# A change to a kernel

A Trainium2 kernel in Tile for eight cores. Each change is traced through the code before it is run; then its result is given, and at the end why.

## The inputs

From the reference program:

~~~python
D_MODEL = 2048
BATCH = 1
SEQ = 512
DEPTH = 1
CHUNK = 64
Q_BLOCK = 128
HEAD_DIM = 128
N_HEADS_DIFF = D_MODEL // 256
DIFF_QK_DIM = HEAD_DIM // 2
N_HEADS_FOX = D_MODEL // 256
WIDTH_DIFF = N_HEADS_DIFF * HEAD_DIM
WIDTH_FOX = N_HEADS_FOX * HEAD_DIM
D_IN_PROJ = 3 * WIDTH_DIFF + 3 * WIDTH_FOX + N_HEADS_FOX
D_FF = 4 * D_MODEL
EPS = 1e-6
OFF_QA = WIDTH_DIFF
OFF_KA = 2 * WIDTH_DIFF
OFF_VA = 3 * WIDTH_DIFF
OFF_QB = 3 * WIDTH_DIFF + WIDTH_FOX
OFF_KB = 3 * WIDTH_DIFF + 2 * WIDTH_FOX
OFF_VB = 3 * WIDTH_DIFF + 3 * WIDTH_FOX
kernel_name = "hybrid_diff_fox_gated_block"
_drawn_inputs = setup_float32
def setup_float32(seed: int = 0) -> dict:
    key = jax.random.key(0)
    ks = jax.random.split(key, 24)
    f32 = jnp.float32
    def dense(k, fan_in, fan_out):
        return jax.random.normal(k, (DEPTH, fan_in, fan_out), f32) * fan_in ** -0.5
    def gain(k, n):
        return 1.0 + 0.05 * jax.random.normal(k, (DEPTH, n), f32)
    def small(k, n, scale=0.01):
        return scale * jax.random.normal(k, (DEPTH, n), f32)
    return {
        "x": jax.random.normal(ks[0], (BATCH, SEQ, D_MODEL), f32),
        "norm_mix": gain(ks[1], D_MODEL),
        "w_in": dense(ks[2], D_MODEL, D_IN_PROJ),
        "b_forget": 2.0 + 0.5 * jax.random.normal(ks[3], (DEPTH, N_HEADS_FOX), f32),
        "qnorm_diff": gain(ks[4], DIFF_QK_DIM),
        "knorm_diff": gain(ks[5], DIFF_QK_DIM),
        "lambda_q1": small(ks[6], DIFF_QK_DIM, 0.1),
        "lambda_k1": small(ks[7], DIFF_QK_DIM, 0.1),
        "lambda_q2": small(ks[8], DIFF_QK_DIM, 0.1),
        "lambda_k2": small(ks[9], DIFF_QK_DIM, 0.1),
        "subln_diff": gain(ks[10], HEAD_DIM),
        "qnorm_fox": gain(ks[11], HEAD_DIM),
        "knorm_fox": gain(ks[12], HEAD_DIM),
        "w_branch_diff": dense(ks[13], WIDTH_DIFF, D_MODEL),
        "w_branch_fox": dense(ks[14], WIDTH_FOX, D_MODEL),
        "w_gate": dense(ks[15], D_MODEL, 2 * D_MODEL),
        "b_gate": small(ks[16], 2 * D_MODEL),
        "w_out": dense(ks[17], D_MODEL, D_MODEL),
        "norm_mlp": gain(ks[18], D_MODEL),
        "w_mlp_up": dense(ks[19], D_MODEL, D_FF),
        "w_mlp_down": dense(ks[20], D_FF, D_MODEL),
    }
def setup_float32(seed=0):
    import zlib
    import numpy as np
    out = dict(_drawn_inputs(seed))
    spreads = {}
    factors = {'qnorm_diff': 3.07,
     'lambda_q1': 132.872,
     'lambda_k2': 166.166,
     'qnorm_fox': 6.37,
     'knorm_fox': 7.322,
     'b_gate': 24.169,
     'lambda_k1': 4.879}
    for name, (base, spread) in spreads.items():
        noise = np.random.default_rng([zlib.crc32(name.encode()), seed]).standard_normal(out[name].shape)
        drawn = base * np.exp(spread * noise) if base else spread * noise
        out[name] = __import__('jax').numpy.asarray(drawn.astype(out[name].dtype))
    for name, factor in factors.items():
        out[name] = (out[name] * factor).astype(out[name].dtype)
    return out
def setup_inputs():
    return {k: jnp.asarray(v).astype(jnp.bfloat16) for k, v in setup_float32(0).items()}
~~~

## The kernel

This version passes the check below. Lines that stand in the diff are not repeated here, as marked.

~~~python
import heapq
from concourse import mybir
import concourse.bass as bass
from concourse.masks import make_identity
ALL = [list(range(8))]
BF = mybir.dt.bfloat16
F32 = mybir.dt.float32
ALU = mybir.AluOpType
AF = mybir.ActivationFunctionType
AX = mybir.AxisListType
EPS = 1e-6
NEG = -1.0e30
SYNC = mybir.DependencyInfo(mybir.DependencyClass.Sync, mybir.DependencyReason.DATA)
def input_shard_spec():
    c = ("core_a", "core_b", "hbm")
    return {
        "x": (None, None, c),
        "norm_mix": (None, c),
        "norm_mlp": (None, c),
        "w_branch_diff": (None, None, c),
        "w_branch_fox": (None, None, c),
        "w_out": (None, None, c),
        "w_mlp_up": (None, None, c),
        "w_mlp_down": (None, c, None),
    }
class Pipe:
    def __init__(self):
# ... lines 28 to 35 stand in the diff
            ready, _, gen = heapq.heappop(self.heap)
            self.now = max(self.now, ready)
            r = next(gen, None)
            if r is not None:
                self.now += r[0]
                self.add(gen, r[1])
    def mm(self, cost, fn):
        self.step(self.now)
        fn()
        self.now += cost
def kernel(tc, ins, outs):
    nc = tc.nc
    ET = mybir.EngineType
    with (
        tc.manual_schedule(engines={ET.PE, ET.DVE, ET.Activation, ET.Pool, ET.SP}),
        tc.sbuf_pool(name="big", bufs=1) as big,
        tc.sbuf_pool(name="cst", bufs=1) as cst,
        tc.sbuf_pool(name="wk", bufs=1) as wk,
        tc.psum_pool(name="ps", bufs=1) as ps,
    ):
        emit(tc, nc, ins, outs[0], big, cst, wk, ps)
def emit(tc, nc, ins, out, big, cst, wk, ps):
    V, A, P, T, S = nc.vector, nc.scalar, nc.gpsimd, nc.tensor, nc.sync
    def after(inst, earlier):
        tc.add_manual_dep(inst.ins, earlier.ins.name, SYNC, reason="load order")
    w_d = big.tile([128, 16, 385], BF, name="w_d", offset=0)
    w_f = big.tile([128, 16, 384], BF, name="w_f", offset=12320)
    wg = [big.tile([128, 16, 256], BF, name=f"wg{i}", offset=24608 + 8192 * i) for i in range(2)]
    hT = big.tile([128, 8, 2, 512], BF, name="hT", offset=40992)
    orv = [[big.tile([128, 8, 256], BF, name=f"orv{b}{h}", offset=57376 + 4096 * (2 * b + h)) for h in range(2)] for b in range(2)]
    mrv = [[big.tile([128, 8, 256], BF, name=f"mrv{h}{m}", offset=73760 + 4096 * (2 * h + m)) for m in range(2)] for h in range(2)]
    wb = big.tile([128, 16, 256], BF, name="wb", offset=90144)
    wo = big.tile([128, 16, 256], BF, name="wo", offset=98336)
    wu = big.tile([128, 16, 1024], BF, name="wu", offset=106528)
    def psa(nm):
        return ps.tile([128, 512], F32, name=nm, tag="a", bufs=4)
    def pstr(nm):
        return ps.tile([128, 1024], BF, name=nm, tag="tr", bufs=2)
    def pspv(nm):
        return ps.tile([128, 512], F32, name=nm, tag="pv", bufs=2)
    def gather(cc, sem, dst, src, pat="R p f -> S p R f"):
        inc = cc.remote_dma_broadcast_einops(dst, src, remote_sem=sem, repeat=pat)
        cc.wait_inc(sem, inc, acquire=[dst])
    xn = cst.tile([128, 4, 256], BF, name="xn")
    small = cst.tile([128, 2], BF, name="small")
    xsrc = ins["x"][0].rearrange("(t p) c -> p t c", p=128)
    A.dma_start(out=xn[:, 0:2, :], in_=xsrc[:, 0:2, :])
    A.dma_start(out=small[:], in_=ins["norm_mix"][0].rearrange("(k p) -> p k", p=128))
    A.dma_start(out=xn[:, 2:4, :], in_=xsrc[:, 2:4, :])
    pid = nc.sync.partition_id()
    pidv = nc.vector.partition_id()
    wgsrc = ins["w_gate"][0].rearrange("(k p) c -> p k c", p=128)
    def load_gate(b, k0, k1):
# ... lines 89 to 94 stand in the diff
    c1 = tc.collective(
        replica_groups=ALL,
        shared_outs=[ssr[:], hT[:]] + [o[:] for b in orv for o in b] + [m[:] for h in mrv for m in h],
        sems=13,
    )
    cc = c1.__enter__()
    sems = list(cc.sems)
    ones = cst.tile([128, 128], F32, name="ones")
    P.memset(ones[:], 1.0)
    onesb = cst.tile([128, 128], BF, name="onesb")
    P.memset(onesb[:], 1.0)
    expo = cst.tile([128, 4], F32, name="expo")
    P.memset(expo[:], -0.5)
    E = cst.tile([128, 512], F32, name="E")
    P.iota(E[:], pattern=[[1, 512]], base=-384, channel_multiplier=-1, allow_small_or_imprecise_dtypes=True)
    g1 = cst.tile([128, 2], F32, name="g1")
    V.tensor_copy(out=g1[:], in_=small[:])
    warm = psa("warm")
    def warmup(n):
        for _ in range(n):
            T.matmul(warm[:, 0:128], lhsT=ident[:], rhs=ident[:], start=True, stop=True)
    warmup(12)
    xT = cst.tile([128, 2, 512], BF, name="xT")
# ... lines 118 to 138 stand in the diff
    warmup(16)
    chain = []
    def load(o, i, depth=3):
        d = S.dma_start(out=o, in_=i)
        if len(chain) >= depth:
# ... lines 144 to 180 stand in the diff
        chain.append(d)
    load(wb[:, 0:8, :], ins["w_branch_diff"][0].rearrange("(k p) c -> p k c", p=128))
    load(wb[:, 8:16, :], ins["w_branch_fox"][0].rearrange("(k p) c -> p k c", p=128))
    wosrc = ins["w_out"][0].rearrange("(k p) c -> p k c", p=128)
    for k0 in (0, 8):
        load(wo[:, k0 : k0 + 8, :], wosrc[:, k0 : k0 + 8, :])
    wusrc = ins["w_mlp_up"][0].rearrange("(k p) c -> p k c", p=128)
    def load_up(k0):
        return load(wu[:, k0 : k0 + 2, :], wusrc[:, k0 : k0 + 2, :], depth=2)
    for k0 in range(0, 10, 2):
        load_up(k0)
    M = cst.tile([128, 128], BF, name="M")
    P.memset(M[:], 0.0)
    P.affine_select(out=M[:], in_=M[:], pattern=[[-1, 128]], compare_op=ALU.is_ge, fill=NEG, base=0, channel_multiplier=1)
    U = cst.tile([128, 128], F32, name="U")
    P.memset(U[:], -1.0)
    P.affine_select(out=U[:], in_=U[:], pattern=[[1, 128]], compare_op=ALU.is_ge, fill=0.0, base=0, channel_multiplier=-1)
    sl8 = cst.tile([128, 8], F32, name="sl8")
    for h in range(8):
        P.memset(sl8[:, h : h + 1], 2.0 ** -(h + 1))
    nsl = cst.tile([128, 1], F32, name="nsl")
    V.tensor_copy(out=nsl[:], in_=sl8[:, bass.ds(pidv, 1)])
    A.activation(out=E[:], in_=E[:], func=AF.Abs, scale=nsl[:])
    V.tensor_scalar(out=E[:], in0=E[:], scalar1=-1.0, scalar2=None, op0=ALU.mult)
    V.memset(E[0:64, 448:512], NEG)
    vx = cst.tile([128, 4], F32, name="vx")
    V.tensor_reduce(out=vx[:], in_=ssr[:].rearrange("p r t -> p t r"), axis=AX.X, op=ALU.add)
    V.tensor_scalar(out=vx[:], in0=vx[:], scalar1=1.0 / 2048, scalar2=EPS, op0=ALU.mult, op1=ALU.add)
    r1 = cst.tile([128, 4], F32, name="r1")
    P.tensor_tensor(out=r1[:], in0=vx[:], in1=expo[:], op=ALU.pow)
    evx = cst.tile([128, 4], F32, name="evx")
    V.tensor_scalar(out=evx[:], in0=vx[:], scalar1=EPS, scalar2=None, op0=ALU.mult)
    rhb = cst.tile([128, 4], BF, name="rhb")
# ... lines 214 to 220 stand in the diff
    gz = [cst.tile([128, 2, 2, 256], F32, name=f"gz{m}") for m in range(2)]
    def gate_evac(b, m, pg):
        V.tensor_tensor(out=gz[m][:, :, b, :], in0=pg[:].rearrange("p (h f) -> p h f", h=2), in1=R1[:].rearrange("p (h f) -> p h f", h=2), op=ALU.mult)
    pg = [psa(f"pgd{m}") for m in range(2)]
    for t in range(4):
        for k0, k1 in ((0, 8), (8, 16)) if t == 0 else ((0, 16),):
            for m in range(2):
                for k in range(k0, k1):
                    T.matmul(pg[m][:, t * 128 : (t + 1) * 128], lhsT=wg[0][:, k, m * 128 : (m + 1) * 128], rhs=hT[:, k // 2, k % 2, t * 128 : (t + 1) * 128], start=(k == 0), stop=(k == 15))
    pR = pspv("pR")
    for j in range(2):
        T.matmul(pR[:], lhsT=onesb[:], rhs=rd[:, j].rearrange("p t f -> p (t f)"), start=(j == 0), stop=(j == 1))
    A.copy(out=R1[:], in_=pR[:])
    for m in range(2):
        gate_evac(0, m, pg[m])
    sf = cst.tile([128, 12], F32, name="sf")
    V.tensor_copy(out=sf[:], in_=sm2[:])
    gq = cst.tile([128, 2], F32, name="gq")
    V.tensor_scalar(out=gq[:, 0:1], in0=sf[:, 0:1], scalar1=sf[:, 1:2], scalar2=64.0**-0.5, op0=ALU.mult, op1=ALU.mult)
    V.tensor_scalar(out=gq[:, 1:2], in0=sf[:, 2:3], scalar1=sf[:, 3:4], scalar2=128.0**-0.5, op0=ALU.mult, op1=ALU.mult)
    gsub = cst.tile([128, 1], F32, name="gsub")
    V.tensor_scalar(out=gsub[:], in0=sf[:, 4:5], scalar1=0.8, scalar2=None, op0=ALU.mult)
    hb = cst.tile([128, 4], F32, name="hb")
    V.tensor_scalar(out=hb[:], in0=sf[:, 8:12], scalar1=0.5, scalar2=None, op0=ALU.mult)
    lsum = cst.tile([128, 2], F32, name="lsum")
    ljunk = wk.tile([128, 64], F32, name="ljunk")
    for j in range(2):
        V.tensor_tensor_reduce(out=ljunk[:], in0=lamv[:, 2 * j, :], in1=lamv[:, 2 * j + 1, :], scale=1.0, scalar=0.0, op0=ALU.mult, op1=ALU.add, accum_out=lsum[:, j : j + 1])
    lexp = cst.tile([128, 2], F32, name="lexp")
    A.activation(out=lexp[:], in_=lsum[:], func=AF.Exp)
    neglam = cst.tile([128, 1], F32, name="neglam")
    V.tensor_scalar(out=neglam[:], in0=lexp[:, 1:2], scalar1=lexp[:, 0:1], scalar2=-0.2, op0=ALU.subtract, op1=ALU.add)
    kT = [cst.tile([128, 512], BF, name=f"kT{b}") for b in range(2)]
    vv = [[cst.tile([128, 128], BF, name=f"v{b}{t}") for t in range(4)] for b in range(2)]
    os_ = [[cst.tile([128, 256], BF, name=f"os{b}{h}") for h in range(2)] for b in range(2)]
    cb = cst.tile([128, 512], F32, name="cb")
    osem = {(b, h): sems.pop(0) for b in range(2) for h in range(2)}
    def softmax(lg, bias, n, p, s):
        nl = wk.tile([128, 512], F32, name="nl", bufs=3)
        nm = wk.tile([128, 1], F32, name="nm", bufs=3)
        V.tensor_tensor_reduce(out=nl[:, 0:n], in0=lg, in1=bias, scale=-1.0, scalar=3.0e38, op0=ALU.add, op1=ALU.min, accum_out=nm[:])
        A.activation(out=p, in_=nl[:, 0:n], func=AF.Exp, bias=nm[:], scale=-1.0, accum_out=s)
    y = cst.tile([128, 4], F32, name="y")
    cb_done = []
    def forget():
        ya = wk.tile([128, 4], F32, name="ya")
        A.activation(out=ya[:], in_=y[:], func=AF.Abs)
        A.activation(out=ya[:], in_=ya[:], func=AF.Exp, scale=-1.0)
        A.activation(out=ya[:], in_=ya[:], func=AF.Ln, bias=1.0)
        lf = wk.tile([128, 4], F32, name="lf")
        V.scalar_tensor_tensor(out=lf[:], in0=y[:], scalar=0.0, in1=ya[:], op0=ALU.min, op1=ALU.subtract)
        nx = wk.tile([128, 4], F32, name="nx")
        V.memset(nx[:, 0:1], 0.0)
        for t in range(1, 4):
            V.tensor_tensor(out=nx[:, t : t + 1], in0=nx[:, t - 1 : t], in1=lf[:, t - 1 : t], op=ALU.subtract)
# ... lines 276 to 287 stand in the diff
        sq = wk.tile([128, 256], F32, name="sq", bufs=2)
        A.activation(out=sq[:], in_=pq[:, 0:256], func=AF.Square, scale=float(w) ** -0.5)
        A.activation(out=vv[b][t][:], in_=pq[:, 256:384], func=AF.Copy, scale=r1[:, t : t + 1])
        if b == 0:
            V.tensor_scalar(out=y[:, t : t + 1], in0=pq[:, 384:385], scalar1=r1[:, t : t + 1], scalar2=sf[:, 5:6], op0=ALU.mult, op1=ALU.add)
        s4 = wk.tile([128, 4], F32, name="s4", bufs=2)
        V.tensor_reduce(out=s4[:, 0:ns], in_=sq[:].rearrange("p (s w) -> p s w", s=ns), axis=AX.X, op=ALU.add)
# ... lines 295 to 312 stand in the diff
            p = wk.tile([128, 2, 512], BF, name="p", bufs=2)
            for i in range(2):
# ... lines 315 to 334 stand in the diff
        pT = wk.tile([128, 512], BF, name="pT", bufs=2)
        if b == 0:
# ... lines 337 to 343 stand in the diff
        on = wk.tile([128, 128], BF, name="on", bufs=2)
        if b == 0:
            o2 = wk.tile([128, 128], F32, name="o2", bufs=2)
            so = wk.tile([128, 1], F32, name="so", bufs=2)
            A.activation(out=o2[:], in_=po[:, 0:128], func=AF.Square, scale=rc[:, 0:1], accum_out=so[:])
# ... lines 349 to 360 stand in the diff
        if b == 0:
# ... lines 362 to 368 stand in the diff
                d = load_up(k0)
# ... lines 370 to 375 stand in the diff
                if b == 0 or gf_done[m]:
                    tanh(b, m)
        tanhs_on.append(1)
    def tanh(b, m):
        g = gz[m][:, :, b, :]
        A.activation(out=g, in_=g, func=AF.Tanh, bias=hb[:, 2 * b + m : 2 * b + m + 1], scale=0.5)
    tanhs_on = []
    gf_done = [False, False]
    pipe = Pipe()
    for pair in range(2):
        pq = [psa(f"pqd{2 * pair + i}") for i in range(2)]
        for k in range(16):
            for i in range(2):
# ... lines 389 to 407 stand in the diff
    ms = [[wk.tile([128, 256], BF, name=f"ms{h}{m}") for m in range(2)] for h in range(2)]
    pb = {}
    def branch(h, m, b):
        if b == 0:
            pb[h, m] = psa(f"pb{h}{m}")
        for k in range(8):
            pipe.mm(131, lambda: T.matmul(pb[h, m][:, b * 256 : (b + 1) * 256], lhsT=wb[:, 8 * b + k, m * 128 : (m + 1) * 128], rhs=orv[b][h][:, k, :], start=(k == 0), stop=(k == 7)))
    for h in range(2):
        for m in range(2):
            branch(h, m, 0)
    pipe.step()
    for h in range(2):
        for m in range(2):
            branch(h, m, 1)
            gm = big.tile([128, 512], F32, name=f"gm{h}{m}", offset=32800 + 2048 * m)
            V.scalar_tensor_tensor(out=gm[:], in0=gz[m][:, h, :, :].rearrange("p b f -> p (b f)"), scalar=1.0, in1=pb[h, m][:], op0=ALU.add, op1=ALU.mult)
            V.tensor_tensor(out=ms[h][m][:], in0=gm[:, 0:256], in1=gm[:, 256:512], op=ALU.add)
            gather(cc, sems.pop(0), mrv[h][m][:], ms[h][m][:])
    c1.__exit__(None, None, None)
    xrv = [[big.tile([128, 8, 256], BF, name=f"xrv{h}{m}", offset=40992 + 4096 * (2 * h + m)) for m in range(2)] for h in range(2)]
    ssr2 = cst.tile([128, 8, 4], F32, name="ssr2")
    c2 = tc.collective(replica_groups=ALL, shared_outs=[x[:] for h in xrv for x in h] + [ssr2[:]], sems=5)
    cc = c2.__enter__()
    sems = list(cc.sems)
    x2T = cst.tile([128, 2, 512], BF, name="x2T")
    sq2 = big.tile([128, 2, 512], BF, name="sq2", offset=94240)
    xs = [[wk.tile([128, 256], BF, name=f"xs{h}{m}") for m in range(2)] for h in range(2)]
    for h in range(2):
        pw = [psa(f"pw{h}{m}") for m in range(2)]
        for mk in range(2):
            for m in range(2):
                for k in range(8):
                    T.matmul(pw[m][:, 0:256], lhsT=wo[:, 2 * k + mk, m * 128 : (m + 1) * 128], rhs=mrv[h][mk][:, k, :], start=(mk == 0 and k == 0), stop=(mk == 1 and k == 7))
        for m in range(2):
            po = pw[m]
            x2 = x2T[:, m, h * 256 : (h + 1) * 256]
            V.scalar_tensor_tensor(out=x2, in0=po[:, 0:256], scalar=0.5, in1=xT[:, m, h * 256 : (h + 1) * 256], op0=ALU.mult, op1=ALU.add)
            V.tensor_scalar(out=xs[h][m][:], in0=x2, scalar1=sf[:, 6 + m : 7 + m], scalar2=None, op0=ALU.mult)
            gather(cc, sems.pop(0), xrv[h][m][:], xs[h][m][:])
            A.activation(out=sq2[:, m, h * 256 : (h + 1) * 256], in_=x2, func=AF.Square)
    u = big.tile([128, 8, 512], BF, name="u", offset=32800)
# ... lines 449 to 455 stand in the diff
            pu = psa(f"pu{h}{mp}")
            for j in range(2):
                m = 2 * mp + j
                for mk in range(2):
                    for k in range(8):
                        mm = T.matmul(pu[:, j * 256 : (j + 1) * 256], lhsT=wu[:, 2 * k + mk, m * 128 : (m + 1) * 128], rhs=xrv[h][mk][:, k, :], start=(mk == 0 and k == 0), stop=(mk == 1 and k == 7))
            rl = big.tile([128, 2, 256], F32, name=f"rl{h}{mp}", offset=90144 + 2048 * (mp % 2))
            A.activation(out=rl[:], in_=pu[:].rearrange("p (j f) -> p j f", j=2), func=AF.Relu)
            V.tensor_tensor(out=u[:, 2 * mp : 2 * mp + 2, h * 256 : (h + 1) * 256], in0=rl[:], in1=rl[:], op=ALU.mult)
            if h == 0 and mp == 1:
                for k in range(8):
                    d = load(wdn[k][:], wdsrc[:, k, :])
                    if k == 0:
                        after(d, mm)
                pss = pspv("pss")
                for t in range(4):
                    for m in range(2):
                        T.matmul(pss[:, t : t + 1], lhsT=sq2[:, m, t * 128 : (t + 1) * 128], rhs=onesb[:, 0:1], start=(m == 0), stop=(m == 1))
# ... lines 474 to 492 stand in the diff
        off = 4096 * t + 1024 * q0
        arv.append(big.tile([128, 8, w], BF, name=f"arv{i}", offset=57376 + off))
# ... lines 495 to 528 stand in the diff
            if i > 0:
                finish(i - 1)
        finish(np_ - 1)
~~~

## The check

Each version is built for the chip and then run in the instruction-level simulator with its race detector on. The run must end, and the outputs must be finite and agree with the reference within bounds. A version can fail by a data race, a semaphore race, a deadlock, NaN or inf, wrong values, a read of memory that it has not written, or a refusal by the build. The simulator fills memory that was never written with NaN and refuses most reads of bytes that still belong to an earlier tile. Tile gives a tile its slot at its first write; tiles of one tag take their slots in the order in which the code first writes them, while other ready work may be reordered; a deadlock over slots is found when the kernel is built.

## Change 1, to the kernel above

~~~diff
--- before.py
+++ after.py
@@ -28,8 +28,12 @@
         self.now = 0.0
         self.heap = []
         self.n = 0
-    def add(self, gen, delay):
-        heapq.heappush(self.heap, (self.now + delay, self.n, gen))
+        self.free = {"A": 0.0, "D": 0.0, "P": 0.0}
+    def op(self, e, cost, t):
+        self.free[e] = max(self.free[e], t) + cost
+        return self.free[e] + 130
+    def add(self, gen, ready=None):
+        heapq.heappush(self.heap, (self.now if ready is None else ready, self.n, gen))
         self.n += 1
     def step(self, until=None):
         while self.heap and (until is None or self.heap[0][0] <= until):
@@ -89,6 +93,8 @@
         return S.dma_start(out=wg[b][:, k0:k1, :], in_=wgsrc[:, k0:k1, bass.ds(pid * 256 + 2048 * b, 256)])
     load_gate(0, 0, 4)
     load_gate(0, 4, 8)
+    wfl = ins["w_in"][0].rearrange("(k p) c -> p k c", p=128)
+    S.dma_start(out=w_d[:, :, 384:385], in_=wfl[:, :, bass.ds(pid + 6144, 1)])
     ident = cst.tile([128, 128], BF, name="ident")
     make_identity(nc, ident[:])
     ssr = cst.tile([128, 8, 4], F32, name="ssr")
@@ -118,21 +124,17 @@
     hs = [wk.tile([128, 2, 128], BF, name=f"hs{t}") for t in range(4)]
     ss = cst.tile([128, 4], F32, name="ss")
     junk = wk.tile([128, 256], F32, name="junk")
-    pth = pstr("pth")
+    pth = [ps.tile([128, 1024], BF, name=f"pth{t}", tag="tr" if t < 2 else "pv", bufs=2) for t in range(4)]
+    hops = []
     for t in range(4):
         for k in range(2):
-            T.transpose(pth[:, (2 * t + k) * 128 : (2 * t + k + 1) * 128], xn[:, t, k * 128 : (k + 1) * 128], ident[:])
-    hops = []
+            T.transpose(pth[t][:, k * 128 : (k + 1) * 128], xn[:, t, k * 128 : (k + 1) * 128], ident[:])
+        hops.append(V.tensor_tensor(out=hs[t][:], in0=pth[t][:, 0:256].rearrange("p (k f) -> p k f", k=2), in1=g1[:].unsqueeze(2).to_broadcast([128, 2, 128]), op=ALU.mult))
+        gather(cc, sems.pop(0), hT[:, :, :, t * 128 : (t + 1) * 128], hs[t][:], "R p k f -> S p R k f")
+        sq_last = A.activation(out=junk[:], in_=xn[:, t, :], func=AF.Square, accum_out=ss[:, t : t + 1])
+    gather(cc, sems.pop(0), ssr[:], ss[:])
     for t in range(4):
-        hops.append(V.tensor_scalar(out=hs[t][:, 0, :], in0=pth[:, t * 256 : t * 256 + 128], scalar1=g1[:, 0:1], scalar2=None, op0=ALU.mult))
-        A.activation(out=hs[t][:, 1, :], in_=pth[:, t * 256 + 128 : t * 256 + 256], func=AF.Copy, scale=g1[:, 1:2])
-        gather(cc, sems.pop(0), hT[:, :, :, t * 128 : (t + 1) * 128], hs[t][:], "R p k f -> S p R k f")
-        if t % 2 == 0:
-            V.tensor_tensor_reduce(out=junk[:], in0=xn[:, t, :], in1=xn[:, t, :], scale=1.0, scalar=0.0, op0=ALU.mult, op1=ALU.add, accum_out=ss[:, t : t + 1])
-        else:
-            A.activation(out=junk[:], in_=xn[:, t, :], func=AF.Square, accum_out=ss[:, t : t + 1])
-    gather(cc, sems.pop(0), ssr[:], ss[:])
-    V.tensor_copy(out=xT[:].rearrange("p k (t f) -> p t k f", t=4), in_=pth[:].rearrange("p (t k f) -> p t k f", t=4, k=2))
+        V.tensor_copy(out=xT[:, :, t * 128 : (t + 1) * 128], in_=pth[t][:, 0:256].rearrange("p (k f) -> p k f", k=2))
     for k0 in (8, 12):
         d = load_gate(0, k0, k0 + 4)
         after(d, hops[0])
@@ -144,37 +146,33 @@
             after(d, chain[-depth])
         chain.append(d)
         return d
-    wfl = ins["w_in"][0].rearrange("(k p) c -> p k c", p=128)
     sm2 = cst.tile([128, 12], BF, name="sm2")
     lamv = cst.tile([128, 4, 64], BF, name="lamv")
     def col(name):
         return ins[name][0].rearrange("(p o) -> p o", o=1)
     bgs = ins["b_gate"][0].rearrange("(b k p) -> p b k", p=128, b=2)
+    for j, nm in ((0, "qnorm_diff"), (1, "knorm_diff")):
+        A.dma_start(out=sm2[0:64, j : j + 1], in_=col(nm))
+        A.dma_start(out=sm2[64:128, j : j + 1], in_=col(nm))
+    for j, nm in ((2, "qnorm_fox"), (3, "knorm_fox"), (4, "subln_diff")):
+        A.dma_start(out=sm2[:, j : j + 1], in_=col(nm))
+    for j, nm in enumerate(("lambda_q1", "lambda_k1", "lambda_q2", "lambda_k2")):
+        A.dma_start(out=lamv[:, j, :], in_=ins[nm].broadcast_to([128, 64]))
+    A.dma_start(out=sm2[:, 6:8], in_=ins["norm_mlp"][0].rearrange("(k p) -> p k", p=128))
     little = [(sm2[:, 5:6], lambda: ins["b_forget"][:, bass.ds(pid, 1)].broadcast_to([128, 1]))]
-    for j, nm in ((0, "qnorm_diff"), (1, "knorm_diff")):
-        little.append((sm2[0:64, j : j + 1], lambda nm=nm: col(nm)))
-        little.append((sm2[64:128, j : j + 1], lambda nm=nm: col(nm)))
-    for j, nm in ((2, "qnorm_fox"), (3, "knorm_fox"), (4, "subln_diff")):
-        little.append((sm2[:, j : j + 1], lambda nm=nm: col(nm)))
-    for j, nm in enumerate(("lambda_q1", "lambda_k1", "lambda_q2", "lambda_k2")):
-        little.append((lamv[:, j, :], lambda nm=nm: ins[nm].broadcast_to([128, 64])))
-    little.append((sm2[:, 6:8], lambda: ins["norm_mlp"][0].rearrange("(k p) -> p k", p=128)))
     for b in range(2):
         little.append((sm2[:, 8 + 2 * b : 10 + 2 * b], lambda b=b: bgs[:, b, bass.ds(pid * 2, 2)]))
-    d = load(w_d[:, :, 384:385], wfl[:, :, bass.ds(pid + 6144, 1)])
-    after(d, hops[3])
     for k0 in range(0, 16, 4):
         for s in range(3):
-            load(w_d[:, k0 : k0 + 4, s * 128 : (s + 1) * 128], wfl[:, k0 : k0 + 4, bass.ds(pid * 128 + 1024 * s, 128)], depth=5)
+            d = load(w_d[:, k0 : k0 + 4, s * 128 : (s + 1) * 128], wfl[:, k0 : k0 + 4, bass.ds(pid * 128 + 1024 * s, 128)], depth=5)
+            if len(chain) == 1:
+                after(d, hops[3])
             if k0 > 0 and little:
                 o, i = little.pop(0)
                 S.dma_start(out=o, in_=i())
     for k0 in (0, 8):
         for s in range(3):
             load(w_f[:, k0 : k0 + 8, s * 128 : (s + 1) * 128], wfl[:, k0 : k0 + 8, bass.ds(pid * 128 + 3072 + 1024 * s, 128)])
-            if little:
-                o, i = little.pop(0)
-                S.dma_start(out=o, in_=i())
     for k0 in (0, 8):
         d = load_gate(1, k0, k0 + 8)
         after(d, chain[-3])
@@ -214,7 +212,7 @@
     V.tensor_copy(out=rhb[:], in_=r1[:])
     rlo = cst.tile([128, 4], F32, name="rlo")
     V.tensor_tensor(out=rlo[:], in0=r1[:], in1=rhb[:], op=ALU.subtract)
-    rd = wk.tile([128, 2, 4, 128], BF, name="rd")
+    rd = big.tile([128, 2, 4, 128], BF, name="rd", offset=90144)
     for j, r in enumerate((rhb, rlo)):
         V.tensor_tensor(out=rd[:, j], in0=ident[:].unsqueeze(1).to_broadcast([128, 4, 128]), in1=r[:].unsqueeze(2).to_broadcast([128, 4, 128]), op=ALU.mult)
     R1 = cst.tile([128, 512], F32, name="R1")
@@ -276,12 +274,16 @@
         ul = wk.tile([128, 512], F32, name="ul")
         for t in range(4):
             V.tensor_scalar(out=ul[:, t * 128 : (t + 1) * 128], in0=U[:], scalar1=lf[:, t : t + 1], scalar2=nx[:, t : t + 1], op0=ALU.mult, op1=ALU.add)
-        yield 0, 5500
+        x = pipe.op("A", 1600, pipe.op("A", 200, pipe.now))
+        x = pipe.op("D", 1500, x)
+        pipe.free["A"] += 1280
+        yield 0, x + 40
         pc = pspv("pcum")
         T.matmul(pc[:], lhsT=ones[:], rhs=ul[:], start=True, stop=True)
         A.copy(out=cb[:], in_=pc[:])
+        pipe.op("A", 480, pipe.now + 1200)
         cb_done.append(1)
-        yield 1050, 0
+        yield 1050, pipe.now
     def attention(b, t, pq):
         n = (t + 1) * 128
         ns, w = (4, 64) if b == 0 else (2, 128)
@@ -295,18 +297,25 @@
         V.tensor_scalar(out=s4[:, 0:ns], in0=s4[:, 0:ns], scalar1=evx[:, t : t + 1], scalar2=None, op0=ALU.add)
         rs = wk.tile([128, 4], F32, name="rs", bufs=2)
         P.tensor_tensor(out=rs[:, 0:ns], in0=s4[:, 0:ns], in1=expo[:, 0:ns], op=ALU.pow)
+        x = pipe.op("A", 260, pipe.now + 190)
+        pipe.op("A", 250, x)
+        if b == 0:
+            pipe.op("D", 190, pipe.now + 190)
+        x = pipe.op("D", 130, pipe.op("D", 340, x))
+        yield 0, pipe.op("P", 350 + 160 * ns, x)
         qk = wk.tile([128, 256], BF, name="qk", bufs=2)
         V.tensor_tensor(out=qk[:].rearrange("p (s w) -> p s w", s=ns), in0=pq[:, 0:256].rearrange("p (s w) -> p s w", s=ns), in1=rs[:, 0:ns].unsqueeze(2).to_broadcast([128, ns, w]), op=ALU.mult)
-        yield 0, 2400
+        yield 0, pipe.op("D", 340, pipe.now) + 40
         pt = pstr(f"ptq{b}{t}")
         for j in range(2):
             T.transpose(pt[:, j * 128 : (j + 1) * 128], qk[:, j * 128 : (j + 1) * 128], ident[:])
         qT = wk.tile([128, 128], BF, name="qT", bufs=3)
         V.tensor_scalar(out=qT[:], in0=pt[:, 0:128], scalar1=gq[:, b : b + 1], scalar2=None, op0=ALU.mult)
         A.copy(out=kT[b][:, t * 128 : (t + 1) * 128], in_=pt[:, 128:256])
-        yield 130, 800
+        x = pipe.now + 330
+        yield 130, max(pipe.op("D", 190, x), pipe.op("A", 160, x)) + 40
         while b == 1 and not cb_done:
-            yield 0, 300
+            yield 0, pipe.now + 300
         s = wk.tile([128, 2], F32, name="s", bufs=2)
         rc = wk.tile([128, 2], F32, name="rc", bufs=3)
         if b == 0:
@@ -315,20 +324,29 @@
                 lg = psa(f"lg{t}{i}")
                 T.matmul(lg[:, 0:n], lhsT=qT[64 * i : 64 * i + 64, :], rhs=kT[0][64 * i : 64 * i + 64, 0:n], start=True, stop=True)
                 softmax(lg[:, 0:n], E[:, 384 - 128 * t : 512], n, p[:, i, 0:n], s[:, i : i + 1])
+            x = pipe.now
+            for i in range(2):
+                x = max(x, pipe.now + (i + 1) * n / 1.95) + 190
+                x = pipe.op("D", 90 + 1.04 * n, x)
+                x2 = pipe.op("A", 280 + 0.83 * n, x)
+                x = pipe.now
+            yield 2 * n / 1.95, x2
             V.reciprocal(out=rc[:], in_=s[:])
             c = wk.tile([128, 1], F32, name="c", bufs=2)
             V.tensor_scalar(out=c[:], in0=rc[:, 1:2], scalar1=s[:, 0:1], scalar2=neglam[:], op0=ALU.mult, op1=ALU.mult)
             pc = wk.tile([128, 512], BF, name="pc", bufs=2)
             V.scalar_tensor_tensor(out=pc[:, 0:n], in0=p[:, 1, 0:n], scalar=c[:], in1=p[:, 0, 0:n], op0=ALU.mult, op1=ALU.add)
-            yield n / 1.95, 1400 + 3.2 * n
+            yield 0, pipe.op("D", 530 + 1.04 * n, pipe.now) + 40
         else:
             pc = wk.tile([128, 512], BF, name="pf", bufs=2)
             lg = psa(f"lf{t}")
             T.matmul(lg[:, 0:n], lhsT=qT[:], rhs=kT[1][:, 0:n], start=True, stop=False)
             T.matmul(lg[:, n - 128 : n], lhsT=ident[:], rhs=M[:], start=False, stop=True)
             softmax(lg[:, 0:n], cb[:, 0:n], n, pc[:, 0:n], s[:, 0:1])
+            x = pipe.op("A", 280 + 0.83 * n, pipe.op("D", 90 + 1.04 * n, pipe.now + n / 1.95 + 260))
+            yield n / 1.95 + 66, x + 40
             V.reciprocal(out=rc[:, 0:1], in_=s[:, 0:1])
-            yield n / 1.95 + 66, 900 + 2.0 * n
+            pipe.op("D", 80, pipe.now)
         pt = pstr(f"ptp{b}{t}")
         for j in range(t + 1):
             T.transpose(pt[:, j * 128 : (j + 1) * 128], pc[:, j * 128 : (j + 1) * 128], ident[:])
@@ -337,7 +355,8 @@
             A.copy(out=pT[:, 0:n], in_=pt[:, 0:n])
         else:
             V.tensor_copy(out=pT[:, 0:n], in_=pt[:, 0:n])
-        yield n / 1.95, 450 + 1.0 * n
+        x = pipe.now + n / 1.95 + 190
+        yield n / 1.95, pipe.op("A", 60 + 0.83 * n, x) + 40 if b == 0 else pipe.op("D", 70 + 0.55 * n, x) + 40
         po = pspv(f"po{b}{t}")
         for j in range(t + 1):
             T.matmul(po[:, 0:128], lhsT=pT[:, j * 128 : (j + 1) * 128], rhs=vv[b][j][:], start=(j == 0), stop=(j == t))
@@ -349,12 +368,13 @@
             V.tensor_scalar(out=so[:], in0=so[:], scalar1=1.0 / 128, scalar2=EPS, op0=ALU.mult, op1=ALU.add)
             ro = wk.tile([128, 1], F32, name="ro", bufs=2)
             P.tensor_tensor(out=ro[:], in0=so[:], in1=expo[:, 0:1], op=ALU.pow)
-            yield n / 1.95, 1500
+            x = pipe.op("A", 340, pipe.now + n / 1.95 + 190)
+            yield n / 1.95, pipe.op("P", 510, pipe.op("D", 70, x))
             V.tensor_scalar(out=on[:], in0=po[:, 0:128], scalar1=ro[:], scalar2=rc[:, 0:1], op0=ALU.mult, op1=ALU.mult)
-            yield 0, 450
+            yield 0, pipe.op("D", 320, pipe.now) + 40
         else:
             V.tensor_scalar(out=on[:], in0=po[:, 0:128], scalar1=rc[:, 0:1], scalar2=None, op0=ALU.mult)
-            yield n / 1.95, 600
+            yield n / 1.95, pipe.op("D", 260, pipe.now + n / 1.95 + 190) + 40
         pt = pstr(f"pto{b}{t}")
         T.transpose(pt[:, 0:128], on[:], ident[:])
         dst = os_[b][t // 2][:, (t % 2) * 128 : (t % 2) * 128 + 128]
@@ -362,7 +382,9 @@
             V.tensor_scalar(out=dst, in0=pt[:, 0:128], scalar1=gsub[:], scalar2=None, op0=ALU.mult)
         else:
             last_o = V.tensor_copy(out=dst, in_=pt[:, 0:128])
+        x = pipe.op("D", 190, pipe.now + 260)
         if t % 2 == 1:
+            pipe.op("P", 50, x)
             gather(cc, osem[b, t // 2], orv[b][t // 2][:], os_[b][t // 2][:])
         if b == 1 and t == 3:
             for k0 in range(10, 16, 2):
@@ -370,6 +392,7 @@
                 if k0 == 10:
                     after(d, last_o)
             tanhs()
+        yield 66, pipe.now
     def tanhs():
         for m in range(2):
             for b in range(2):
@@ -389,19 +412,20 @@
                 t = 2 * pair + i
                 pipe.mm(198, lambda: T.matmul(pq[i][:, 0:385], lhsT=hT[:, k // 2, k % 2, t * 128 : (t + 1) * 128], rhs=w_d[:, k, :], start=(k == 0), stop=(k == 15)))
         for i in range(2):
-            pipe.add(attention(0, 2 * pair + i, pq[i]), 100 + 1200 * i)
+            pipe.add(attention(0, 2 * pair + i, pq[i]))
         if pair == 1:
-            pipe.add(forget(), 1400)
+            pipe.add(forget(), pipe.now + 600)
     for t in range(4):
         pq = psa(f"pqf{t}")
         for k in range(16):
             pipe.mm(197, lambda: T.matmul(pq[:, 0:384], lhsT=hT[:, k // 2, k % 2, t * 128 : (t + 1) * 128], rhs=w_f[:, k, :], start=(k == 0), stop=(k == 15)))
-        pipe.add(attention(1, t, pq), 100)
+        pipe.add(attention(1, t, pq))
     for m in range(2):
         pgf = psa(f"pgf{m}")
         for k in range(16):
             pipe.mm(263, lambda: T.matmul(pgf[:], lhsT=wg[1][:, k, m * 128 : (m + 1) * 128], rhs=hT[:, k // 2, k % 2, :], start=(k == 0), stop=(k == 15)))
         gate_evac(1, m, pgf)
+        pipe.op("D", 600, pipe.now + 190)
         gf_done[m] = True
         if tanhs_on:
             tanh(1, m)
@@ -449,7 +473,10 @@
     wdn = [big.tile([128, 2048], BF, name=f"wdn{k}", offset=4096 * k if k < 6 else 24608 + 4096 * (k - 6)) for k in range(8)]
     wdsrc = ins["w_mlp_down"][0].rearrange("(k p) c -> p k c", p=128)
     ss2 = cst.tile([128, 4], F32, name="ss2")
-    x2n = cst.tile([128, 4, 256], BF, name="x2n")
+    xsel = [wk.tile([128, 2, 2048], BF, name="xsel0"), big.tile([128, 2, 2048], BF, name="xsel1", offset=98336)]
+    for x in xsel:
+        P.memset(x[:], 0.0)
+    v2 = cst.tile([128, 4], F32, name="v2")
     r2 = cst.tile([128, 4], F32, name="r2")
     for h in range(2):
         for mp in range(4):
@@ -474,19 +501,18 @@
                 V.tensor_copy(out=ss2[:], in_=pss[:, 0:4])
                 gather(cc, sems.pop(0), ssr2[:], ss2[:])
                 c2.__exit__(None, None, None)
-            if h == 1 and mp < 2:
-                for t in (2 * mp, 2 * mp + 1):
+            if h == 1 and mp == 1:
+                V.tensor_reduce(out=v2[:], in_=ssr2[:].rearrange("p r t -> p t r"), axis=AX.X, op=ALU.add)
+                V.tensor_scalar(out=v2[:], in0=v2[:], scalar1=1.0 / 2048, scalar2=EPS, op0=ALU.mult, op1=ALU.add)
+                V.reciprocal(out=r2[:], in_=v2[:])
+            if h == 1 and mp in (1, 2):
+                for t in (2 * mp - 2, 2 * mp - 1):
                     pt = pstr(f"ptn{t}")
                     for m in range(2):
                         T.transpose(pt[:, m * 128 : (m + 1) * 128], x2T[:, m, t * 128 : (t + 1) * 128], ident[:])
-                    V.tensor_copy(out=x2n[:, t, :], in_=pt[:, 0:256])
-            if h == 1 and mp == 2:
-                V.tensor_reduce(out=r2[:], in_=ssr2[:].rearrange("p r t -> p t r"), axis=AX.X, op=ALU.add)
-                V.tensor_scalar(out=r2[:], in0=r2[:], scalar1=1.0 / 2048, scalar2=EPS, op0=ALU.mult, op1=ALU.add)
-                V.reciprocal(out=r2[:], in_=r2[:])
-    pieces = [(0, 0, 4), (1, 0, 4), (2, 0, 4), (3, 0, 2), (3, 2, 3), (3, 3, 4)]
+                    V.tensor_scalar(out=xsel[t // 2][:, t % 2, bass.ds(pidv * 256, 256)], in0=pt[:, 0:256], scalar1=v2[:, t : t + 1], scalar2=None, op0=ALU.mult)
+    pieces = [(t, q, q + 2) for t in range(3) for q in (0, 2)] + [(3, 0, 2), (3, 2, 3), (3, 3, 4)]
     np_ = len(pieces)
-    base = {}
     arv, frv = [], []
     for i, (t, q0, q1) in enumerate(pieces):
         w = 64 * (q1 - q0)
@@ -495,34 +521,29 @@
         frv.append(big.tile([128, 8, w], BF, name=f"frv{i}", offset=73760 + off))
     with tc.collective(replica_groups=ALL, shared_outs=[a[:] for a in arv] + [f[:] for f in frv], sems=2 * np_) as cc:
         sems = list(cc.sems)
-        parts = {}
         def finish(i):
             t, q0, q1 = pieces[i]
             w = 64 * (q1 - q0)
             fs = wk.tile([128, w], BF, name=f"fs{i}")
             if t < 3:
-                pr = wk.tile([128, 256], F32, name="acc")
+                pr = wk.tile([128, 128], F32, name="acc", bufs=2)
                 V.tensor_reduce(out=pr[:], in_=arv[i][:].rearrange("p r f -> p f r"), axis=AX.X, op=ALU.add)
             else:
                 pr = pspv(f"pr{i}")
                 for r in range(8):
                     T.matmul(pr[:, 0:w], lhsT=ident[:], rhs=arv[i][:, r, :], start=(r == 0), stop=(r == 7))
-            V.scalar_tensor_tensor(out=fs[:], in0=pr[:, 0:w], scalar=r2[:, t : t + 1], in1=x2n[:, t, 64 * q0 : 64 * q1], op0=ALU.mult, op1=ALU.add)
+            V.tensor_scalar(out=fs[:], in0=pr[:, 0:w], scalar1=r2[:, t : t + 1], scalar2=None, op0=ALU.mult)
             gather(cc, sems.pop(0), frv[i][:], fs[:])
-            S.dma_start(out=out[0, t * 128 : (t + 1) * 128, :].rearrange("p (r f) -> p r f", r=8)[:, :, 64 * q0 : 64 * q1], in_=frv[i][:])
+            S.dma_start(out=out[0, t * 128 : (t + 1) * 128, 512 * q0 : 512 * q1].rearrange("p (r f) -> p r f", r=8), in_=frv[i][:])
         for i, (t, q0, q1) in enumerate(pieces):
             w = 64 * (q1 - q0)
-            part = big.tile([128, 8, w], BF, name=f"part{i}", offset=90144 + (4096 * (i % 2) if t < 3 else 4096 + 1024 * q0))
+            part = big.tile([128, 8, w], BF, name=f"part{i}", offset=90144 + 4096 * (t % 2) + 1024 * q0)
+            flat = part[:].rearrange("p r f -> p (r f)")
             for q in range(q0, q1):
                 pd = psa(f"pd{t}{q}")
                 for k in range(8):
-                    T.matmul(pd[:].rearrange("p (r f) -> p r f", r=8), lhsT=u[:, k, t * 128 : (t + 1) * 128], rhs=wdn[k][:].rearrange("p (r q f) -> p r q f", r=8, q=4)[:, :, q, :], start=(k == 0), stop=(k == 7))
-                dst = part[:, :, 64 * (q - q0) : 64 * (q - q0) + 64]
-                src = pd[:].rearrange("p (r f) -> p r f", r=8)
-                if q % 2 == 0:
-                    V.tensor_copy(out=dst, in_=src)
-                else:
-                    A.copy(out=dst, in_=src)
+                    T.matmul(pd[:], lhsT=u[:, k, t * 128 : (t + 1) * 128], rhs=wdn[k][:, q * 512 : (q + 1) * 512], start=(k == 0), stop=(k == 7))
+                V.tensor_tensor(out=flat[:, 512 * (q - q0) : 512 * (q - q0) + 512], in0=pd[:], in1=xsel[t // 2][:, t % 2, q * 512 : (q + 1) * 512], op=ALU.add)
             sem = sems.pop(0)
             inc = cc.remote_dma_broadcast_einops(arv[i][:], part[:], remote_sem=sem, rearrange="R p S f -> S p R f")
             cc.wait_inc(sem, inc, acquire=[arv[i][:]])
~~~

### Trace

1. Hunks in order.
 - Pipe: adds a per-engine `free` clock and `op`; `add` takes an absolute time.
 - `w_d[:, :, 384:385]` is loaded early on SP.
 - `pth` becomes four PSUM tiles, tags "tr" and "pv". `hs` is formed by one VectorE product per t, the squares go to ScalarE, and `xT` is copied per t.
 - Small loads move to the ACT queue; `little` keeps three entries.
 - `rd` moves from pool `wk` to `big` at offset 90144.
 - The attention and forget generators get new yields.
 - `x2n` is replaced by `xsel` (8192 bytes in `wk`, 8192 at 98336) and `v2`.
 - `pieces` grows to nine, and the down-projection layout, `part` offsets, the residual add and `finish` change.

2. Pipe. `step` runs `self.now += r[0]; self.add(gen, r[1])`, so every yield must now give an absolute second value. Sample yields: `yield 0, x + 40`, `yield 1050, pipe.now`, `yield 0, pipe.now + 300`, and the last, `yield 66, pipe.now`. All are absolute. `pipe` is bound before any generator body runs. The clocks only choose the emission order, and no shape depends on them.

3. Is the early `w_d` column clear of the later loads? It is column 384; the others write `s * 128 : (s + 1) * 128`, at most 383. It sits in the same tile, before the matmuls that read columns 0 to 384.

4. `pth`. A tile is 1024 bf16, or 2048 bytes, one bank. Tags "a" 4, "tr" 2 and "pv" 2 make eight banks. t=0,1 take "tr"; t=2,3 take "pv". Each fills 0:256 by two transposes and is read by the `hs` product and by the `xT` copy. The next "tr" and "pv" tiles (such as `pR`) come later in the code, after those copies. The product has one PSUM input and one SBUF input, so it stays within the limit of one PSUM tensor input that the Trainium skill's PSUM page states. Transposes write bf16 in unit-step even runs. Semaphores of c1: 4 for hT, 1 for ssr, 4 osem, 4 mrv, total 13 = `sems=13`.

5. Small loads. `sm2` columns 0 to 4 and 6:8 and `lamv` come on the ACT queue; 5 and 8:12 come from `little`. Three pops are needed; `k0 > 0` gives 3 × 3 = 9 chances. Every column that `sf` copies is written. `if len(chain) == 1` is true on the first chained load, so the wait on `hops[3]` lands there.

6. `rd`. Line: `rd = big.tile([128, 2, 4, 128], BF, name="rd", offset=90144)`. Size 2 × 4 × 128 × 2 = 2048 bytes, so 90144 to 92192. Who else holds those bytes? `wb = big.tile([128, 16, 256], BF, name="wb", offset=90144)`: 8192 bytes, 90144 to 98336. `rd` therefore covers `wb[:, 0:4, :]`, the first four k-tiles of the diff branch weights.

7. Question: is the use of `rd` finished before `wb` takes its place? By code order:
 - `load(wb[:, 0:8, :], ...)` and `load(wb[:, 8:16, :], ...)` come directly after the gate loads, before `M`, `U`, `nsl` and `r1`;
 - then `V.tensor_tensor(out=rd[:, j], ...)` for j=0,1;
 - then `T.matmul(pR[:], lhsT=onesb[:], rhs=rd[:, j]...)`;
 - much later `branch` reads `lhsT=wb[:, 8 * b + k, ...]`, for b=0 k=0..7 and for b=1 k=8..15.
 So the first write of `wb` precedes that of `rd`, and the last read of `wb` follows the last read of `rd`. The two lifetimes overlap, with `rd` inside that of `wb`. No line reloads `wb` after `rd`.

8. The consequence under Tile. A tile takes its place at its first write, and the bytes pass on once every accessor of the earlier owner is done. `rd` at its first write needs the bytes that `wb` owns, and the release of `wb` depends on its `branch` matmuls. Those are TensorE instructions after the `pR` matmuls in the code. The manual schedule names PE, and the Trainium skill's PSUM page states that matmuls start and complete in program order. `pR` reads `rd`. The cycle is: `rd` write waits for `wb` release; `wb` release waits for the branch matmuls; these wait behind `pR`; `pR` waits for the `rd` write. It also closes by data: `A.copy(out=R1[:], in_=pR[:])` feeds `gate_evac`, and the branch inputs `orv` follow VectorE work queued behind the `rd` write.

9. Do the other reused offsets share this shape? `gm` at 32800 over `wg[1]` is first written after the last `pgf` matmul. `sq2` at 94240, `rl` at 90144 and `part` come after the last `wb` read. Each of those is successive; `rd` alone is nested.

10. `xsel1` at 98336 has 2 × 2048 × 2 = 8192 bytes, exactly `wo`, to 106528. Its memset is written after the `pw` matmuls that last read `wo`, so that reuse is successive. Both tiles are zeroed before VectorE writes 256 columns at `pidv * 256`, so the whole row is defined before the add.

11. Tail arithmetic. Each core adds v2·x in its own 256 columns, the eight parts are summed, and `finish` multiplies by `r2` = 1/v2: the residual comes back once and the feed-forward is scaled by r2. Columns: part slice r holds 512·q0 + r·w + f, and the output line `(r f)` over 512·q0:512·q1 agrees. Piece (0,0,2): w=128, 2048 bytes at 90144. Piece (2,0,2) reuses that place after (0,0,2) is sent. Piece (3,3,4): w=64, 1024 bytes at 90144 + 4096 + 3072 = 97312, ending at 98336. Semaphores: nine pieces, 18 = 2 × 9. `v2` is written in the mp=1 block before its reads, after c2 has exited in h=0.

12. Space: `xsel0` adds 8192 bytes, while `rd` leaving `wk` and `x2n` leaving `cst` return 2048 each, so about 4 KiB is added. The total is not formed here.

13. Weighing. The steps outside 6 to 8 close. The nested ownership of 90144 to 92192 holds on every schedule, since it comes from code order. If ownership were not enforced, `wb[:, 0:4, :]` would carry diagonal rows instead of weights, or the unordered DMA and VectorE writes would race. Tile does tie a place to its release, so the cycle is met first, while the kernel is built. The forecast is a deadlock over the slot of `rd`.

Verdict before the run: it deadlocks (chance of passing: 5 in 100).

### Result

The version deadlocked.

~~~text
concourse.bass_interp.DeadlockException: Deadlock detected!
Tile rd_306 (needed by I-307, InstTensorTensor from kernel.py::217) is waiting for a slot of tag 'offset=90144 bytes=2048 bufs=1 align_bytes=32' of pool 'big' (bufs=1); live tiles on the bytes of that tag's free slots: wb_121.
If tiles on the same bytes must be live at the same time, give one of them other bytes, for example with offset= or a larger ring window.
Core 0, ins I-308, InstTensorTensor from kernel.py::217 deadlocked waiting for instruction I-307, InstTensorTensor from kernel.py::217 to start in instruction I-308
Core 0, ins I-443, InstMatmult from kernel.py::230 deadlocked waiting for instruction I-307, InstTensorTensor from kernel.py::217 to complete in instruction I-443
Core 0, ins I-444, InstMatmult from kernel.py::230 deadlocked waiting for instruction I-308, InstTensorTensor from kernel.py::217 to complete in instruction I-444
Core 0, ins I-444, InstMatmult from kernel.py::230 deadlocked waiting for instruction I-443, InstMatmult from kernel.py::230 to start in instruction I-444
Core 0, ins I-445, InstTensorCopy from kernel.py::231 deadlocked waiting for instruction I-444, InstMatmult from kernel.py::230 to complete in instruction I-445
Core 0, ins I-446, InstTensorTensor from kernel.py::221 deadlocked waiting for instruction I-445, InstTensorCopy from kernel.py::231 to complete in instruction I-446
Core 0, ins I-446, InstTensorTensor from kernel.py::221 deadlocked waiting for instruction I-308, InstTensorTensor from kernel.py::217 to start in instruction I-446
Core 0, ins I-447, InstTensorTensor from kernel.py::221 deadlocked waiting for instruction I-445, InstTensorCopy from kernel.py::231 to complete in instruction I-447
Core 0, ins I-447, InstTensorTensor from kernel.py::221 deadlocked waiting for instruction I-446, InstTensorTensor from kernel.py::221 to start in instruction I-447
Core 0, ins I-449, InstTensorCopy from kernel.py::235 deadlocked waiting for inst
~~~

## Trying a fix

Steps 6 to 8 found it: rd_306 needs 2048 bytes at offset 90144 for I-307 (line 217) while wb_121 lives there; I-443 and I-444 (line 230) wait behind it. The cut message adds nothing else. A repair needs bytes free until after pR: those of xsel0 in wk, first written later.

~~~diff
--- before.py
+++ after.py
@@ -213,5 +213,5 @@
     rlo = cst.tile([128, 4], F32, name="rlo")
     V.tensor_tensor(out=rlo[:], in0=r1[:], in1=rhb[:], op=ALU.subtract)
-    rd = big.tile([128, 2, 4, 128], BF, name="rd", offset=90144)
+    rd = wk.tile([128, 2, 4, 128], BF, name="rd", tag="rx", bufs=1)
     for j, r in enumerate((rhb, rlo)):
         V.tensor_tensor(out=rd[:, j], in0=ident[:].unsqueeze(1).to_broadcast([128, 4, 128]), in1=r[:].unsqueeze(2).to_broadcast([128, 4, 128]), op=ALU.mult)
@@ -474,5 +474,5 @@
     wdsrc = ins["w_mlp_down"][0].rearrange("(k p) c -> p k c", p=128)
     ss2 = cst.tile([128, 4], F32, name="ss2")
-    xsel = [wk.tile([128, 2, 2048], BF, name="xsel0"), big.tile([128, 2, 2048], BF, name="xsel1", offset=98336)]
+    xsel = [wk.tile([128, 2, 2048], BF, name="xsel0", tag="rx", bufs=1), big.tile([128, 2, 2048], BF, name="xsel1", offset=98336)]
     for x in xsel:
         P.memset(x[:], 0.0)
~~~

The two tiles share one 8192-byte slot, which xsel0 needs anyway, so wk does not grow beyond the change. rd is first written before xsel0, and its last reads are the pR matmuls; no earlier instruction needs xsel0, so the reuse is successive. wb keeps its bytes and its early load. Remaining risks are the unknown space total and a slot order in the new yields that the first deadlock hid; both weigh less than the closed cycle. Chance of passing: 80 in 100.

The patched version deadlocked.

~~~text
concourse.bass_interp.DeadlockException: Deadlock detected!
Tile rc_875 (needed by I-933, InstReciprocal from kernel.py::348) is waiting for a slot of tag 'rc' (without tag= or offset=, a tile's tag is its name) of pool 'wk' (bufs=3); all of that tag's slots are held by rc_760, rc_783, rc_853.
Tile po10_955 (needed by I-956, InstMatmult from kernel.py::362) is waiting for a slot of tag 'pv' of pool 'ps' (bufs=2); all of that tag's slots are held by po02_921, po03_942.
If the tiles on a line above must be live at the same time, raise bufs= for their tag or give some of them another tag.
Core 0, ins I-938, InstTensorCopy from kernel.py::357 deadlocked waiting for instruction I-933, InstReciprocal from kernel.py::348 to start in instruction I-938
[cut]
~~~

### A second try, on top of the first

The first fault is gone: the message names neither rd nor wb. It hid another, and is cut. Four rc tiles are live where `rc` has bufs=3: rc_760, rc_783 and rc_853 wait for readers whose instructions are likely written later, while I-933 (line 348, the b=1 reciprocal) heads the VectorE queue for rc_875. Likewise po10_955 needs "pv" while po02_921 and po03_942 hold both slots, and its own VectorE reader follows it at once. The change's new yields interleave more attention blocks than the tags hold. More rc slots add none to "pv", and "pv" itself cannot be given more, since PSUM's eight banks are given out. One repair is to hold a first write back until enough earlier tiles have their readers written, in order of t, because later blocks read earlier kT, vv and os_. The same slip threatens qk, qT, s, p, pT, on, pcum and tag "a".

~~~diff
--- before.py
+++ after.py
@@ -30,4 +30,14 @@
         self.n = 0
         self.free = {"A": 0.0, "D": 0.0, "P": 0.0}
+        self.held = {"pq": 0, "qk": 0, "qT": 0, "r": 0, "po": 0, "out": 0}
+        self.seq = {"qk": 0, "qT": 0, "r": 0, "out": 0}
+    def take(self, key, a, n):
+        while self.seq[key] != a or self.held[key] >= n:
+            yield 0, self.now + 50
+        self.seq[key] += 1
+        self.held[key] += 1
+    def drain(self):
+        while self.held["pq"] > 2:
+            self.step(self.heap[0][0])
     def op(self, e, cost, t):
         self.free[e] = max(self.free[e], t) + cost
@@ -279,4 +289,6 @@
         pipe.free["A"] += 1280
         yield 0, x + 40
+        while pipe.held["po"] >= 2:
+            yield 0, pipe.now + 50
         pc = pspv("pcum")
         T.matmul(pc[:], lhsT=ones[:], rhs=ul[:], start=True, stop=True)
@@ -296,5 +308,5 @@
         V.tensor_reduce(out=s4[:, 0:ns], in_=sq[:].rearrange("p (s w) -> p s w", s=ns), axis=AX.X, op=ALU.add)
         V.tensor_scalar(out=s4[:, 0:ns], in0=s4[:, 0:ns], scalar1=evx[:, t : t + 1], scalar2=None, op0=ALU.add)
-        rs = wk.tile([128, 4], F32, name="rs", bufs=2)
+        rs = wk.tile([128, 4], F32, name="rs", bufs=4)
         P.tensor_tensor(out=rs[:, 0:ns], in0=s4[:, 0:ns], in1=expo[:, 0:ns], op=ALU.pow)
         x = pipe.op("A", 260, pipe.now + 190)
@@ -304,7 +316,10 @@
         x = pipe.op("D", 130, pipe.op("D", 340, x))
         yield 0, pipe.op("P", 350 + 160 * ns, x)
+        yield from pipe.take("qk", 4 * b + t, 2)
         qk = wk.tile([128, 256], BF, name="qk", bufs=2)
         V.tensor_tensor(out=qk[:].rearrange("p (s w) -> p s w", s=ns), in0=pq[:, 0:256].rearrange("p (s w) -> p s w", s=ns), in1=rs[:, 0:ns].unsqueeze(2).to_broadcast([128, ns, w]), op=ALU.mult)
+        pipe.held["pq"] -= 1
         yield 0, pipe.op("D", 340, pipe.now) + 40
+        yield from pipe.take("qT", 4 * b + t, 3)
         pt = pstr(f"ptq{b}{t}")
         for j in range(2):
@@ -313,8 +328,10 @@
         V.tensor_scalar(out=qT[:], in0=pt[:, 0:128], scalar1=gq[:, b : b + 1], scalar2=None, op0=ALU.mult)
         A.copy(out=kT[b][:, t * 128 : (t + 1) * 128], in_=pt[:, 128:256])
+        pipe.held["qk"] -= 1
         x = pipe.now + 330
         yield 130, max(pipe.op("D", 190, x), pipe.op("A", 160, x)) + 40
         while b == 1 and not cb_done:
             yield 0, pipe.now + 300
+        yield from pipe.take("r", 4 * b + t, 2)
         s = wk.tile([128, 2], F32, name="s", bufs=2)
         rc = wk.tile([128, 2], F32, name="rc", bufs=3)
@@ -331,4 +348,5 @@
                 x2 = pipe.op("A", 280 + 0.83 * n, x)
                 x = pipe.now
+            pipe.held["qT"] -= 1
             yield 2 * n / 1.95, x2
             V.reciprocal(out=rc[:], in_=s[:])
@@ -345,4 +363,5 @@
             softmax(lg[:, 0:n], cb[:, 0:n], n, pc[:, 0:n], s[:, 0:1])
             x = pipe.op("A", 280 + 0.83 * n, pipe.op("D", 90 + 1.04 * n, pipe.now + n / 1.95 + 260))
+            pipe.held["qT"] -= 1
             yield n / 1.95 + 66, x + 40
             V.reciprocal(out=rc[:, 0:1], in_=s[:, 0:1])
@@ -359,4 +378,5 @@
         yield n / 1.95, pipe.op("A", 60 + 0.83 * n, x) + 40 if b == 0 else pipe.op("D", 70 + 0.55 * n, x) + 40
         po = pspv(f"po{b}{t}")
+        pipe.held["po"] += 1
         for j in range(t + 1):
             T.matmul(po[:, 0:128], lhsT=pT[:, j * 128 : (j + 1) * 128], rhs=vv[b][j][:], start=(j == 0), stop=(j == t))
@@ -372,8 +392,11 @@
             yield n / 1.95, pipe.op("P", 510, pipe.op("D", 70, x))
             V.tensor_scalar(out=on[:], in0=po[:, 0:128], scalar1=ro[:], scalar2=rc[:, 0:1], op0=ALU.mult, op1=ALU.mult)
+            pipe.held["po"] -= 1
             yield 0, pipe.op("D", 320, pipe.now) + 40
         else:
             V.tensor_scalar(out=on[:], in0=po[:, 0:128], scalar1=rc[:, 0:1], scalar2=None, op0=ALU.mult)
+            pipe.held["po"] -= 1
             yield n / 1.95, pipe.op("D", 260, pipe.now + n / 1.95 + 190) + 40
+        yield from pipe.take("out", 4 * b + t, 1)
         pt = pstr(f"pto{b}{t}")
         T.transpose(pt[:, 0:128], on[:], ident[:])
@@ -393,4 +416,6 @@
                     after(d, last_o)
             tanhs()
+        pipe.held["out"] -= 1
+        pipe.held["r"] -= 1
         yield 66, pipe.now
     def tanhs():
@@ -414,12 +439,16 @@
         for i in range(2):
             pipe.add(attention(0, 2 * pair + i, pq[i]))
+            pipe.held["pq"] += 1
         if pair == 1:
             pipe.add(forget(), pipe.now + 600)
     for t in range(4):
+        pipe.drain()
         pq = psa(f"pqf{t}")
         for k in range(16):
             pipe.mm(197, lambda: T.matmul(pq[:, 0:384], lhsT=hT[:, k // 2, k % 2, t * 128 : (t + 1) * 128], rhs=w_f[:, k, :], start=(k == 0), stop=(k == 15)))
         pipe.add(attention(1, t, pq))
+        pipe.held["pq"] += 1
     for m in range(2):
+        pipe.drain()
         pgf = psa(f"pgf{m}")
         for k in range(16):
@@ -432,4 +461,6 @@
     ms = [[wk.tile([128, 256], BF, name=f"ms{h}{m}") for m in range(2)] for h in range(2)]
     pb = {}
+    while pipe.seq["r"] < 8:
+        pipe.step(pipe.heap[0][0])
     def branch(h, m, b):
         if b == 0:
~~~

At most two blocks pass "r" at once, so s, rc, p, pc, pT, on and po fit their slots; qk and qT have their own limits, and pcum waits for a free "pv". Held pq tiles leave tag "a" a slot for lg, and every lg is written before the pb tiles take all four. Tickets run in one order and nothing downstream waits upstream, so the generators end. Two more rs tiles cost little space. Risks are faults in the tail. Chance of passing: 77 in 100.

The patched version passed the check.

The build and the run now pass, so both deadlocks are cured; the patched version was not run on a chip. Both named tags, "rc" and "pv", are relieved by the one limit "r". It gives up overlap between attention blocks. The tickets, the limits on qk and qT, the `drain` calls and the extra `rs` buffers were not tested alone, so some may order more than needed. The count for "out" never binds, since no yield lies between its `take` and its release; only its order acts. The new yields stay, as does `xsel`.

## Why change 1 failed

The rule, which the check and both messages bear out, is that a tile's first write waits until every accessor of the slot's earlier owner is done. Before the change `rd` had bytes of its own in `wk`, so `wb` could be loaded early beside it.

The second fault follows the same rule over tags. Under this manual schedule each engine takes its instructions in the order in which they are written. A reader of the slot's earlier tile may still be written after the new tile's first write, if neither that reader nor anything it needs waits for the new tile. If such a reader is written later, behind an instruction on its own engine that waits for the new tile, neither can start. For b=1 the reader of `po` is written directly after its matmuls, so it blocks the VectorE queue for the older blocks. Fixed delays in the yields spaced the blocks before the change. The new clocks space them otherwise and look at no slot, whereas `take` and the test on `pipe.held["po"]` do.

On a chip. The build stops while the instructions are being ordered, so no program exists and nothing reaches a chip.

The trace in hindsight. The forecast of a deadlock over the slot of `rd` was right. Steps 6 to 8 decided it: byte overlap, nested lifetimes, then the wait on the release. Step 9 holds for `gm` over `wg[1]`: `wg[1]` starts at 24608 + 8192 = 32800, and `gm` is first written after the last `pgf` matmul in the code.

Step 2 says that the clocks only choose the emission order, and it stops there. That order decides whether an older tile's reader is written before a newer tile's first write, so it can deadlock the build by itself. The statement in step 13 that the steps outside 6 to 8 close was therefore too wide: with `rd` moved, the build stopped on the tags "rc" and "pv". Counting the tiles held across each yield against `bufs` would have raised the question.

The result settles the doubt in step 13: ownership of the bytes is enforced at build. The pass bears out the tail arithmetic of step 11, whose lines stand unchanged. The space of step 12 also fits, though with `rd` in the slot of `xsel0` and two more `rs` buffers.

To carry over. When a tile is moved to a fixed offset inside another tile's bytes, compare first write and last read of both: if the tile written second is first written before the other's last use in the code, its first write waits on a release that may depend on it. When a change alters the order in which blocks are written, count for each tag the tiles whose readers are still unwritten against its `bufs`. Where the new tile finds no slot free by that count, ask whether each of those tiles has a reader that stands behind something that waits for the new tile.
